# Start of the output phase in the fused Hyena/FNet/RG-LRU layer: first branch product interleaved with the z splits, z splits moved ahead of branch takes, za wait and early-semaphore clears postponed

A Trainium2 kernel in raw Bass, reviewed for correctness before it was run.

## The reference

~~~python
import math
import jax, jax.numpy as jnp
from jax import lax
import numpy as np
D_MODEL = 1024
BATCH = 1
SEQ = 256
DEPTH = 1
DEC_BATCH = 1
DEC_SEQ = 1024
PAST_LEN = 256
GRID_W = 64
EPS = 1e-6
D_HY = 512
HY_SHORT = 3
N_BANDS = 8
FILT_EMB = 1 + 2 * N_BANDS
FILT_HID = 64
DECAY_SLOW = -math.log(1e-2) / 1.5
DECAY_FAST = -math.log(1e-2) / 0.3
D_FN = 512
N_FN_GROUPS = 4
FN_GROUP = D_FN // N_FN_GROUPS
D_RG = 1024
N_RG_BLOCKS = 8
RG_BLOCK = D_RG // N_RG_BLOCKS
RG_CONV = 4
RG_C = 8.0
D_FF = -(-8 * D_MODEL // (3 * 256)) * 256
D_IN = 3 * D_HY + D_FN + 2 * D_RG + 3 * D_MODEL
SPLITS = (3 * D_HY, 3 * D_HY + D_FN, 3 * D_HY + D_FN + D_RG, 3 * D_HY + D_FN + 2 * D_RG)
kernel_name = 'hybrid_hyena_fnet_rglru_prefix_step'
def rmsnorm(x, g):
    xf = x.astype(jnp.float32)
    y = xf * lax.rsqrt(jnp.mean(xf * xf, axis=-1, keepdims=True) + EPS)
    return (y * g.astype(jnp.float32)).astype(x.dtype)
def depthwise_conv(x, w, b, pad_l, pad_r):
    L = x.shape[1]
    xp = jnp.pad(x, ((0, 0), (pad_l, pad_r), (0, 0)))
    out = b
    for k in range(w.shape[0]):
        out = out + xp[:, k:k + L] * w[k]
    return out
def hyena_filters(L, fw1, fb1, fw2, fb2, fw3, ffreq):
    f32 = jnp.float32
    t = jnp.arange(L, dtype=f32) / L
    ang = 2.0 * math.pi * t[:, None] * jnp.arange(1, N_BANDS + 1, dtype=f32)
    feats = jnp.concatenate([t[:, None], jnp.sin(ang), jnp.cos(ang)], axis=-1)
    freq = ffreq.astype(f32)
    h = jnp.sin(freq * (feats @ fw1.astype(f32) + fb1.astype(f32)))
    h = jnp.sin(freq * (h @ fw2.astype(f32) + fb2.astype(f32)))
    h = (h @ fw3.astype(f32)).reshape(L, 2, 2, D_HY)
    deltas = jnp.linspace(DECAY_SLOW, DECAY_FAST, D_HY, dtype=f32)
    h = h * jnp.exp(-t[:, None] * deltas)[:, None, None, :]
    fwd = h[:, :, 0]
    bwd = h[1:, :, 1][::-1]
    k = jnp.concatenate([fwd, jnp.zeros((1, 2, D_HY), f32), bwd], axis=0)
    k = k * lax.rsqrt(jnp.sum(k * k, axis=0, keepdims=True) + EPS)
    return jnp.fft.rfft(k, axis=0)
def fft_conv(z, kf):
    L = z.shape[1]
    zf = jnp.fft.rfft(z, n=2 * L, axis=1)
    return jnp.fft.irfft(zf * kf, n=2 * L, axis=1)[:, :L]
def hyena_branch(u, conv_w, conv_b, kf, bias):
    u = depthwise_conv(u, conv_w, conv_b, HY_SHORT // 2, HY_SHORT - 1 - HY_SHORT // 2).astype(jnp.float32)
    v, x1, x2 = jnp.split(u, 3, axis=-1)
    bias = bias.astype(jnp.float32)
    z = x1 * (fft_conv(v, kf[:, 0]) + bias[0] * v)
    z = x2 * (fft_conv(z, kf[:, 1]) + bias[1] * z)
    return z
def fnet_branch(u):
    B, L, _ = u.shape
    g = u.astype(jnp.float32).reshape(B, L, N_FN_GROUPS, FN_GROUP)
    return jnp.real(jnp.fft.fft2(g, axes=(1, 3), norm='ortho')).reshape(B, L, D_FN)
def _lin_combine(e1, e2):
    a1, b1 = e1
    a2, b2 = e2
    return a1 * a2, a2 * b1 + b2
def rglru_scan(x, w_r, b_r, w_i, b_i, lam, h0, reverse, reset):
    f32 = jnp.float32
    B, L, _ = x.shape
    xb = x.reshape(B, L, N_RG_BLOCKS, RG_BLOCK)
    r = jax.nn.sigmoid(jnp.einsum('blnc,ncd->blnd', xb, w_r.astype(f32)).reshape(B, L, D_RG) + b_r.astype(f32))
    i = jax.nn.sigmoid(jnp.einsum('blnc,ncd->blnd', xb, w_i.astype(f32)).reshape(B, L, D_RG) + b_i.astype(f32))
    log_a = -RG_C * r * jax.nn.softplus(-lam.astype(f32))
    a = jnp.exp(log_a)
    mult = jnp.sqrt(-jnp.expm1(2.0 * log_a))
    if reset:
        mult = mult.at[:, L - 1 if reverse else 0].set(1.0)
    A, Bc = lax.associative_scan(_lin_combine, (a, mult * (i * x)), axis=1, reverse=reverse)
    h = Bc + A * h0[:, None, :]
    final = h[:, 0] if reverse else h[:, -1]
    return h, final
def trunk_layer(x, mod, rg_h0, reset, lp):
    (n1, n2, w_in, hcw, hcb, fw1, fb1, fw2, fb2, fw3, ffreq, hbias, w_a, w_b,
     rcw, rcb, wr, br, wi, bi, lam, w_c, w_o, w_gu, w_down) = lp
    dt = x.dtype
    L = x.shape[1]
    sh1, sc1, g1, sh2, sc2, g2 = jnp.split(mod[:, None, :].astype(dt), 6, axis=-1)
    h = rmsnorm(x, n1) * (1 + sc1) + sh1
    u = h @ w_in
    u_hy, u_fn, u_rx, u_ry, u_g = jnp.split(u, SPLITS, axis=-1)
    kf = hyena_filters(L, fw1, fb1, fw2, fb2, fw3, ffreq)
    y_a = hyena_branch(u_hy, hcw, hcb, kf, hbias).astype(dt) @ w_a
    y_b = fnet_branch(u_fn).astype(dt) @ w_b
    xr = depthwise_conv(u_rx, rcw, rcb, RG_CONV // 2, RG_CONV - 1 - RG_CONV // 2).astype(jnp.float32)
    h_f, s_f = rglru_scan(xr, wr[0], br[0], wi[0], bi[0], lam[0], rg_h0[:, 0], False, reset)
    h_b, s_b = rglru_scan(xr, wr[1], br[1], wi[1], bi[1], lam[1], rg_h0[:, 1], True, reset)
    y_c = ((h_f + h_b).astype(dt) * jax.nn.gelu(u_ry)) @ w_c
    ga, gb, gc = jnp.split(jax.nn.sigmoid(u_g), 3, axis=-1)
    x = x + g1 * ((ga * y_a + gb * y_b + gc * y_c) @ w_o)
    h = rmsnorm(x, n2) * (1 + sc2) + sh2
    gt, up = jnp.split(h @ w_gu, 2, axis=-1)
    x = x + g2 * ((jax.nn.silu(gt) * up) @ w_down)
    return x, jnp.stack([s_f, s_b], axis=1)
def setup_inputs(seed: int = 0) -> dict:
    key = jax.random.key(seed)
    ks = iter(jax.random.split(key, 48))
    def nrm(shape, scale):
        return jax.random.normal(next(ks), shape, jnp.float32) * scale
    D = D_MODEL
    lam_u = jax.random.uniform(next(ks), (DEPTH, 2, D_RG), jnp.float32, 0.9, 0.999)
    return {
        'x_prompt': nrm((BATCH, SEQ, D), 1.0),
        'x_sample': nrm((DEC_BATCH, DEC_SEQ, D), 1.0),
        'c': nrm((DEC_BATCH, D), 1.0),
        'state_rglru': nrm((DEC_BATCH, DEPTH, 2, D_RG), 0.5),
        'c_ctx': nrm((D,), 1.0),
        'norm1_g': 1.0 + nrm((DEPTH, D), 0.02),
        'norm2_g': 1.0 + nrm((DEPTH, D), 0.02),
        'w_ada': nrm((DEPTH, D, 6 * D), 0.5 * D ** -0.5),
        'b_ada': nrm((DEPTH, 6 * D), 0.01),
        'w_in': nrm((DEPTH, D, D_IN), D ** -0.5),
        'hy_conv_w': nrm((DEPTH, HY_SHORT, 3 * D_HY), HY_SHORT ** -0.5),
        'hy_conv_b': nrm((DEPTH, 3 * D_HY), 0.01),
        'hy_f_w1': nrm((DEPTH, FILT_EMB, FILT_HID), FILT_EMB ** -0.5),
        'hy_f_b1': nrm((DEPTH, FILT_HID), 0.1),
        'hy_f_w2': nrm((DEPTH, FILT_HID, FILT_HID), FILT_HID ** -0.5),
        'hy_f_b2': nrm((DEPTH, FILT_HID), 0.1),
        'hy_f_w3': nrm((DEPTH, FILT_HID, 4 * D_HY), FILT_HID ** -0.5),
        'hy_f_freq': 1.0 + nrm((DEPTH, FILT_HID), 0.1),
        'hy_bias': nrm((DEPTH, 2, D_HY), 0.1),
        'w_a': nrm((DEPTH, D_HY, D), D_HY ** -0.5),
        'w_b': nrm((DEPTH, D_FN, D), D_FN ** -0.5),
        'rg_conv_w': nrm((DEPTH, RG_CONV, D_RG), RG_CONV ** -0.5),
        'rg_conv_b': nrm((DEPTH, D_RG), 0.01),
        'rg_wr': nrm((DEPTH, 2, N_RG_BLOCKS, RG_BLOCK, RG_BLOCK), RG_BLOCK ** -0.5),
        'rg_br': nrm((DEPTH, 2, D_RG), 0.01),
        'rg_wi': nrm((DEPTH, 2, N_RG_BLOCKS, RG_BLOCK, RG_BLOCK), RG_BLOCK ** -0.5),
        'rg_bi': nrm((DEPTH, 2, D_RG), 0.01),
        'rg_lam': jnp.log(lam_u) - jnp.log1p(-lam_u),
        'w_c': nrm((DEPTH, D_RG, D), D_RG ** -0.5),
        'w_o': nrm((DEPTH, D, D), D ** -0.5),
        'w_gu': nrm((DEPTH, D, 2 * D_FF), D ** -0.5),
        'w_down': nrm((DEPTH, D_FF, D), D_FF ** -0.5),
        'final_g': 1.0 + nrm((D,), 0.02),
    }
def reference(x_prompt, x_sample, c, state_rglru, c_ctx, norm1_g, norm2_g, w_ada, b_ada, w_in,
              hy_conv_w, hy_conv_b, hy_f_w1, hy_f_b1, hy_f_w2, hy_f_b2, hy_f_w3, hy_f_freq, hy_bias,
              w_a, w_b, rg_conv_w, rg_conv_b, rg_wr, rg_br, rg_wi, rg_bi, rg_lam, w_c, w_o,
              w_gu, w_down, final_g):
    xp = x_prompt
    xs = x_sample
    ctx_states = []
    for l in range(DEPTH):
        lp = (norm1_g[l], norm2_g[l], w_in[l], hy_conv_w[l], hy_conv_b[l], hy_f_w1[l], hy_f_b1[l],
              hy_f_w2[l], hy_f_b2[l], hy_f_w3[l], hy_f_freq[l], hy_bias[l], w_a[l], w_b[l],
              rg_conv_w[l], rg_conv_b[l], rg_wr[l], rg_br[l], rg_wi[l], rg_bi[l], rg_lam[l],
              w_c[l], w_o[l], w_gu[l], w_down[l])
        mod_ctx = jax.nn.silu(c_ctx[None, :]) @ w_ada[l] + b_ada[l]
        mod_lat = jax.nn.silu(c) @ w_ada[l] + b_ada[l]
        xp, st = trunk_layer(xp, mod_ctx, jnp.zeros((xp.shape[0], 2, D_RG), jnp.float32), True, lp)
        ctx_states.append(st)
        xs, _ = trunk_layer(xs, mod_lat, state_rglru[:, l].astype(jnp.float32), False, lp)
    y_prompt = rmsnorm(xp, final_g)
    y_sample = rmsnorm(xs, final_g)
    new_state_rglru = jnp.stack(ctx_states, axis=1).astype(x_prompt.dtype)
    return (y_prompt, y_sample, new_state_rglru)
_drawn_inputs = setup_inputs
def setup_inputs(seed=0):
    import zlib
    import numpy as np
    out = dict(_drawn_inputs(seed))
    spreads = {}
    factors = {'state_rglru': 8.0,
     'norm1_g': 3.687,
     'norm2_g': 8.0,
     'rg_br': 29.325,
     'rg_bi': 26.166,
     'final_g': 7.554,
     'rg_conv_b': 6.258}
    for name, (base, spread) in spreads.items():
        noise = np.random.default_rng([zlib.crc32(name.encode()), seed]).standard_normal(out[name].shape)
        drawn = base * np.exp(spread * noise) if base else spread * noise
        out[name] = __import__('jax').numpy.asarray(drawn.astype(out[name].dtype))
    for name, factor in factors.items():
        out[name] = (out[name] * factor).astype(out[name].dtype)
    return out
~~~

## The kernel before

This version passed the check below.

Parts that the change does not touch are left out, as marked.

~~~python
import math
from contextlib import ExitStack
import numpy as np
import concourse.bass as bass
from concourse import mybir
F32 = mybir.dt.float32
F32R = mybir.dt.float32r
ALU = mybir.AluOpType
ACT = mybir.ActivationFunctionType
AX_X = mybir.AxisListType.X
P = 128
D = 1024
KD = D // P
LAT, CTX = 1024, 256
T = LAT + CTX
NL, NC = LAT // P, CTX // P
NT = NL + NC
PIECES = [(0, 512, 0), (512, 1024, 0), (1024, 1280, 1)]
SEQS = [(0, LAT, 0), (LAT, T, 1)]
D_HY = 512
CH = D_HY // P
D_FF = 2816
FF = D_FF // P
EPS = 1e-6
RG_C = 8.0
FILT_EMB, FILT_HID = 17, 64
FH = 9 + 3
PAD_LAT, PAD_CTX, PAD_T = 2, 2 + LAT + 2, 2 + LAT + 2 + CTX + 2
HALF_GROUPS = 24
ADA_FIRST = 8
ROWS_FIRST = ADA_FIRST // 2
QUAD, QUADS = 32, 4
U_BY_ACT = [n < 2 * KD and n % KD in (1, 3, 5) for n in range(3 * KD)]
def u_made(n, by_act):
    return U_BY_ACT[:n + 1].count(by_act)
HALF_TILES = ((0, 1, 4, 5, 8, 9), (2, 3, 6, 7, 8, 9))
HALF_T = 6 * P
HALF_PIECES = [(0, 512), (512, HALF_T)]
FIRST_MIX = 3
MIX_BANKS = 5
V_N1, V_N2, V_FG, V_BADA = 0, KD, 2 * KD, 3 * KD
V_HY = V_BADA + 48
V_LAM = V_HY + 64
V_HB = V_LAM + 2 * KD
V_SEL = V_HB + 8
V_ALL = V_SEL + 2
R_MATS = 512
R_CONV, R_CONVB, R_BR, R_BI, R_ST = 0, 4, 5, 7, 9
R_VECS = 11
TILES_L1, TILES_L2, TILES_L3 = 16, 16, 24
TILES_A, TILES_C, TILES_O = 4, 8, 8
# ... lines 52 to 54 left out
MIX_TILES = OUT_TILE0 + 2 * TILES_A + TILES_C + TILES_O
OUT_BANKS = 4
OUT_ORDER = [list(range(KD)), list(range(KD)), list(range(1, KD)) + [0]]
NORM_AT = {2: (0,), 3: (1, 2), 4: (3, 4), 5: (5, 6), 6: (7, 8)}
UNITS = FF
HALF = 512
KH = KD // 2
DOWN_TILE0 = MIX_TILES + 2 * UNITS
N_TILES = DOWN_TILE0 + FF
DOWN_FIRST, DOWN_STEP = 2, 4
DOWN_GROUPS = [list(range(0, DOWN_FIRST))] + [list(range(d, d + DOWN_STEP)) for d in range(DOWN_FIRST, FF, DOWN_STEP)]
ACT_ROWS = 8
RAW_SLOTS = 3
END_BANKS = 4
TWO_PI = [6.28125, 0.0019353071795864769]
ROUND = 1.5 * 2.0 ** 23
PI_BELOW = 3.1415925
SCRATCH = [("hy_s", (16, P, T)), ("k_s", (8, P, 2 * FH * P)), ("gate_s", (24, P, T)), ("za_s", (CH, P, T)),
           ("zb_s", (CH, P, T)), ("zc_s", (KD, P, T)), ("act_s", (FF, P, T)),
           ("x1_s", (P, T))]
COS = [math.cos(math.pi * k / 8) for k in range(5)]
SIN = [math.sin(math.pi * k / 8) for k in range(5)]
# ... lines 77 to 241 left out
HAS_IMAG = [1 <= q <= 7 or q == 10 for q in range(FH)]
IMAG_AT = {q: (19 if q == 10 else 11 + q) for q in range(FH) if HAS_IMAG[q]}
SINGLES = (0, 8, 9, 11)
PAIRS = [(2, 4), (6, 10), (1, 3), (5, 7)]
BLOCKS = [((0, 2, 4, 6), slice(0, 8, 2)), ((8, 9, 10, 11), slice(8, 12)), ((1, 3, 5, 7), slice(1, 8, 2))]
def build_program(nc, dr):
    ctx = ExitStack()
    with ctx:
        def sem(name):
            return ctx.enter_context(nc.semaphore(name))
        def sb(stack, name, shape, dt=F32):
            return stack.enter_context(nc.sbuf_tensor(name, shape, dt))
# ... lines 254 to 279 left out
        banks = ctx.enter_context(nc.psum_tensor("ps", [P, 8 * 512], F32))
# ... lines 281 to 437 left out
        def early(name):
            early_sems.append(early_stack.enter_context(nc.semaphore(name)))
# ... lines 440 to 530 left out
        FILT_UNIT = (0, 1, 2, 3)
        SQUARES_UNIT = 4
        ROW_UNIT = tuple(range(5, 5 + ROWS_FIRST))
        TURN_UNIT = 5 + ROWS_FIRST
# ... lines 535 to 542 left out
        NORM_BANKS = (1, 2, 3)
        LAST = UNITS - 1
        LAST_GROUP = len(DOWN_GROUPS) - 1
        BANK_A, BANK_B, BANK_C, BANK_D, BANK_CG, BANK_CU = 0, 1, 2, 3, 7, 4
        DIFF = V_HY
        END_SUM = (ps[7][:, 0:8], ps[7][:, 8:16], ps[7][:, 16:20])
        END_RSTD = (ps[4][:, 0:512], ps[5][:, 0:512], ps[6][:, 0:256])
# ... lines 550 to 568 left out
        Z_ORDER = [2, 3, 0, 1] + list(range(4, 16))
# ... lines 570 to 577 left out
        LAST_INVERSE = (u3.bank(14 + 13), u3.nth(CH - 1, 14 + 13) + 1)
# ... lines 579 to 587 left out
        def _(sp):
            def load_tile(t, slot):
                sp.dma_start(w_raw[slot][:], stream[t]).then_inc(raw_in[slot], 16)
            def load_ahead(t, slot):
                sp.wait_ge(split_done, t + 1)
                load_tile(t + 2, slot)
            sp.dma_start(feats[:], dr["feats"]).then_inc(filt1_in, 16)
# ... lines 595 to 643 left out
            sp.dma_start(dr["hy_s"][0], hout[0][:]).then_inc(hy_stored[0], 16)
            with sp.Fori(0, 7) as i:
                l1_pass(i, False)
            l1_pass(7, True)
# ... lines 648 to 678 left out
            def load_z(n, src):
                buf, loaded, _, splits = raw_z(n)
                if splits:
                    sp.wait_ge(z_split, splits)
                sp.dma_start(buf[:], src).then_inc(loaded, 16)
            def load_side(n, src):
# ... lines 685 to 694 left out
            def store_gate(c, j):
                for b in range(3):
                    sp.wait_ge(proj_free[b], 6 * c + (L3_TILE0 + j + 2))
                sp.dma_start(dr["gate_s"][6 * c + j], g_st[:]).then_inc(gate_stored, 16)
            def l3_pass(c, first, last):
                t = 6 * c + L3_TILE0
                for order in range(2):
                    load_ahead(t + 3 * order, 3 * order % 2)
                    store_gate(c, 3 * order)
                    if first and order == 0:
                        sp.wait_ge(zc_ready, KD + 1)
                        sp.wait_ge(zc_stored, 16 * KD + 16)
                        sp.dma_start(dr["zc_s"][KD - 1], g_ry[1][:]).then_inc(zc_stored, 16)
                        sp.dma_start(dr["state_out"], fin[:]).then_inc(y_stored, 16)
                        sp.wait_ge(zc_stored, 16 * (2 + KD))
                    sp.wait_ge(z_ready, 2 * c + (order + 1))
                    sp.dma_start(x_b[:], dr["hy_s"][c + (4 + 4 * order)]).then_inc(xg_in, 16)
                    sp.dma_start(hy_k[:], dr["k_s"][c + 4 * order]).then_inc(k_in, 16)
                    if order == 1 and not last:
                        sp.dma_start(v_b[:], dr["hy_s"][c + 1]).then_inc(v_in, 16)
                    if order == 1 and last:
                        load_z(2, dr["zb_s"][2])
                        load_z(3, dr["zb_s"][3])
                    for g in range(3):
                        j = 3 * order + g
                        if g:
                            load_ahead(t + j, j % 2)
                            store_gate(c, j)
                        if last and order == 1 and g == 1:
                            sp.wait_ge(y_ready, 4 * CH)
                            for n in range(2):
                                load_z(n, dr["zb_s"][n])
                            sp.wait_ge(mix_done[LAST_INVERSE[0]], LAST_INVERSE[1])
                            for n in range(2):
                                load_side(n, gate_src[n])
                sp.wait_ge(z_ready, 2 * c + 3)
                sp.dma_start(dr["za_s"][c], z_b[:]).then_inc(za_stored, 16)
            l3_pass(0, True, False)
            with sp.Fori(1, CH - 1) as c:
                l3_pass(c, False, False)
            l3_pass(CH - 1, False, True)
            sp.wait_ge(za_stored, 16 * (1 + CH))
            sp.wait_ge(gate_stored, 16 * (1 + TILES_L3))
            for used in early_sems:
                sp.sem_clear(used)
            for n in range(4, 12):
                load_z(n, z_src[n])
                if n >= 6:
                    load_side(n - 4, gate_src[n - 4])
                if n % 2:
                    load_ahead(OUT_TILE0 + (n - 5) // 2, (n - 5) // 2 % 2)
            for n in range(12, 16):
                load_z(n, z_src[n])
            for n in range(8):
                load_side(8 + n, gate_src[8 + n])
                load_ahead(OUT_TILE0 + 4 + n, n % 2)
            for n in range(8):
                load_side(16 + n, gate_src[16 + n])
                if n % 2:
                    load_ahead(OUT_TILE0 + 12 + n // 2, n // 2 % 2)
            for m in range(KD):
                sp.wait_ge(m_split, m + 1)
                sp.dma_start(x1[:, m, :], dr["x"][m]).then_inc(x_loaded[m], 16)
                load_ahead(OUT_TILE0 + 16 + m, m % 2)
            def load_unit(j):
                sp.wait_ge(g_split, j + 1)
                sp.wait_ge(s34_made, j + 1)
                sp.dma_start(w_raw[0][:], stream[2 * j + (MIX_TILES + 2)]).then_inc(raw_in[0], 16)
                sp.wait_ge(u_split, j + 1)
                sp.dma_start(w_raw[1][:], stream[2 * j + (MIX_TILES + 3)]).then_inc(raw_in[1], 16)
            def store_act(j):
                sp.wait_ge(acts_made, 3 * j + 3)
                sp.dma_start(dr["act_s"][j], act_v).then_inc(acts_stored, 16)
            sp.wait_ge(s12_split, 1)
            load_tile(MIX_TILES, 0)
            load_tile(MIX_TILES + 1, 1)
            v = 2 * KD + OUT_ORDER[2].index(KD - 1)
            sp.wait_ge(o_free[v % OUT_BANKS], v // OUT_BANKS + 1)
            sp.dma_start(dr["x1_s"], act_v).then_inc(row_stored, 16)
            with sp.Fori(0, LAST) as j:
                load_unit(j)
                store_act(j)
            load_unit(LAST)
            sp.wait_ge(a_done, 3 * LAST + 1)
            sp.wait_ge(acts_stored, 16 * DOWN_FIRST)
            for d, h in enumerate((h_hi, h_lo)):
                raw = h[:, 0:3, 0:HALF].bitcast(F32)
                for k, (a, e, _) in enumerate(PIECES):
# ... lines 783 to 794 left out
            Y_PARTS = ((8,), (4, 8), (2, 4, 6, 8))
            for p, (a, e, _) in enumerate(PIECES):
                for lo, hi in zip((0,) + Y_PARTS[p], Y_PARTS[p]):
                    sp.wait_ge(y_out, KD * p + hi)
                    sp.dma_start(dr["y"][:, lo:hi, a:e], x1[:, lo:hi, a:e]).then_inc(y_stored, 16)
            sp.wait_ge(y_stored, 16 + 16 * sum(len(parts) for parts in Y_PARTS))
        @block.gpsimd
        def _(pool):
# ... lines 803 to 810 left out
            r_done = []
            def split(t, slot, hi, lo):
                pool.wait_ge(raw_in[slot % 2], t * 8 + (16 - 8 * (slot % 2)))
                nc.gpsimd.tensor_tensor(hi[:], w_raw[slot % 2][:], zero_col[:].to_broadcast([P, D]),
                                        ALU.add).then_inc(pool_step, 1)
                pool.wait_ge(pool_step, t + (1 + len(r_done)))
                nc.gpsimd.tensor_tensor(lo[:], w_raw[slot % 2][:], hi[:].bitcast(F32),
                                        ALU.subtract).then_inc(split_done, 1)
            split(0, 0, w_hi[0], w_lo[0])
            split(1, 1, w_hi[1], w_lo[1])
            def tile_pair(m):
                for s in range(2):
                    pool.wait_ge(proj_done[2], 2 * m + s)
                    split(2 * m + s, s, w_hi[s], w_lo[s])
            def split_gates(n):
                pool.wait_ge(rpack_in[n % 2], 32 * (n // 2) + 32)
                if n == 0:
                    pool.wait_ge(proj_done[2], L2_TILE0 + 2)
                else:
                    j = RG_UNIT[(n - 1) % 2] + 11
# ... lines 831 to 835 left out
                nc.gpsimd.tensor_tensor(r_lo[:], r_mats[:], r_hi[:].bitcast(F32), ALU.subtract).then_inc(r_split, 1)
            with pool.Fori(1, L2_TILE0 // 2) as m:
                tile_pair(m)
            for n in range(KD):
# ... lines 840 to 848 left out
            for m in range(TILES_O):
                if m in (1, 2):
                    pool.wait_ge(*branch_done(sum(chunks[:len(chunks) - 2 + m]) - 1, 2))
                split(OUT_TILE0 + len(chunks) + m, m, wo_hi[m], wo_lo[m])
            def halves(raw, hi, lo, made, count):
                nc.gpsimd.tensor_tensor(hi[:], raw[:], zero_col[:].to_broadcast([P, D]), ALU.add).then_inc(pool_hi, 1)
                pool.wait_ge(pool_hi, count)
                nc.gpsimd.tensor_tensor(lo[:], raw[:], hi[:].bitcast(F32), ALU.subtract).then_inc(made, 1)
            def remainder(src, hi, lo, made):
                nc.gpsimd.tensor_tensor(lo, src, hi.bitcast(F32), ALU.subtract).then_inc(made, 1)
            s_flat = s_raw[:, :, :].rearrange("p a c -> p (a c)")
            raw0 = 8 * MIX_TILES
# ... lines 861 to 933 left out
        def _(pe):
            mm = nc.tensor.matmul
            def split_product(out, w_pair, x_pair, first, last, onto=False):
                mm(out, w_pair[0], x_pair[0], start=first, stop=False, skip_group_check=onto)
                mm(out, w_pair[0], x_pair[1], start=False, stop=False, skip_group_check=onto)
                return mm(out, w_pair[1], x_pair[0], start=False, stop=last, skip_group_check=onto)
            def projection(use, ws, xs, cols, made=None, pieces=(0, 1, 2)):
                for b in pieces:
                    a, e, _ = PIECES[b]
                    pe.wait_ge(proj_free[b], use)
                    for k, (w, x) in enumerate(zip(ws, xs)):
                        if made:
                            pe.wait_ge(made, len(xs) * b + k + 1)
                        ins = split_product(ps[b][:, 0:e - a], [w[0][:, cols[k]], w[1][:, cols[k]]],
                                            [x[0][:, a:e], x[1][:, a:e]], k == 0, k == len(ws) - 1)
                    ins.then_inc(proj_done[b], 1)
            h_pairs = [(h_hi[:, k, :], h_lo[:, k, :]) for k in range(KD)]
            def projection_tile(t, slot, made=None, pieces=(0, 1, 2)):
                pe.wait_ge(split_done, t + 1)
                projection(t + 1, [(w_hi[slot], w_lo[slot])] * KD, h_pairs,
                           [slice(k * P, k * P + P) for k in range(KD)], made, pieces)
# ... lines 955 to 1008 left out
            for b, (a, e, _) in enumerate(PIECES):
                mm(ps[b][:, 0:e - a], ones[:],
                   rstd_diag[:, a // P:e // P, :].rearrange("p t m -> p (t m)"),
                   start=True, stop=True).then_inc(proj_done[b], 1)
            row_product(1)
            row_product(2)
# ... lines 1015 to 1098 left out
            def l2_pair(m, first):
                for s in range(2):
                    n = 2 * m + s
                    if not (first and s == 0):
                        projection_tile(2 * n + L2_TILE0, 0)
                    if s == 1:
# ... lines 1105 to 1108 left out
                    for j in range(12):
                        out, done = mix_unit(u2, m, RG_UNIT[s] + j)
                        a, e, _ = PIECES[j % 3]
                        at = slice((j // 3) * P, (j // 3 + 1) * P)
                        split_product(out[:, 0:e - a], [r_hi[:, at], r_lo[:, at]],
                                      [xr_hi[:, a:e], xr_lo[0][:, a:e] if a < LAT else xr_lo[1][:, a - LAT:e - LAT]],
                                      True, True).then_inc(done, 1)
                    if s == 0:
                        fnet_channels(m)
            l2_pair(0, True)
            with pe.Fori(1, KD // 2) as m:
                l2_pair(m, False)
            def l3_half(c, order, first, last):
# ... lines 1122 to 1148 left out
                projection_tile(t + 2, slot, pieces=(1,))
                pe.wait_ge(y_ready, 4 * c + (2 * order + 1))
                out, done = mix_unit(u3, c, j0 + 9)
                for s, q in enumerate(SINGLES):
                    o = out[:, s * P:(s + 1) * P]
                    mm(o, hy_z[:, q, :], inv[:, q, 1, :], start=True, stop=False)
                    ins = mm(o, hy_z[:, FH + q, :], inv[:, q, 0, :], start=False, stop=True)
                ins.then_inc(done, 1)
                for j, pair in enumerate(PAIRS):
                    if j == 2:
                        projection_tile(t + 2, slot, pieces=(2,))
                        pe.wait_ge(y_ready, 4 * c + (2 * order + 2))
                    out, done = mix_unit(u3, c, j0 + 10 + j)
                    for s, q in enumerate(pair):
                        o = out[:, s * 256:(s + 1) * 256]
                        mm(o, hy_z[:, q, :], inv[:, q, 1:3, :], start=True, stop=False)
                        ins = mm(o, hy_z[:, FH + q, :], inv[:, q, 0:2, :], start=False, stop=True)
                    ins.then_inc(done, 1)
                if not last:
                    projection_tile(t + 3, 1 - slot, pieces=(0, 1))
            l3_half(0, 0, True, False)
            l3_half(0, 1, False, False)
            with pe.Fori(1, CH - 1) as c:
                for order in range(2):
                    l3_half(c, order, False, False)
            l3_half(CH - 1, 0, False, False)
            l3_half(CH - 1, 1, False, True)
            def branch_product(other, nth, ws, xs, cols):
                bank0, done, free = (3, other_done, other_free) if other else (0, proj_done, proj_free)
                for b, (a, e, _) in enumerate(PIECES):
                    pe.wait_ge(free[b], nth if other else nth + use0)
                    for k, (w, x) in enumerate(zip(ws, xs)):
                        ins = split_product(ps[bank0 + b][:, 0:e - a], [w[0][:, cols[k]], w[1][:, cols[k]]],
                                            [x[0][:, a:e], x[1][:, a:e]], k == 0, k == len(ws) - 1)
                    ins.then_inc(done[b], 1)
            z2_pairs = [(z2_hi[:, k, :], z2_lo[:, k, :]) for k in range(4)]
            def narrow_tiles(first_tile, first_use):
                with pe.Fori(0, 2) as m:
                    for s in range(2):
                        pe.wait_ge(split_done, 2 * m + (first_tile + s + 1))
                        for q in range(2):
                            branch_product(q, 2 * m + (first_use // 2 + s), [(w_hi[s], w_lo[s])] * 4, z2_pairs,
                                           [slice((4 * q + k) * P, (4 * q + k + 1) * P) for k in range(4)])
            def wide_tile(t, nth, slot):
                pe.wait_ge(split_done, t + 1)
                branch_product(slot, nth, [(w_hi[slot], w_lo[slot])] * KD, h_pairs,
                               [slice(k * P, k * P + P) for k in range(KD)])
            pe.wait_ge(z_split, 4)
            for b in range(3):
                pe.wait_ge(mix_free[b], out_base[b])
            narrow_tiles(OUT_TILE0, 0)
            pe.wait_ge(z_split, 12)
            with pe.Fori(0, 4) as m:
                for s in range(2):
                    wide_tile(2 * m + (OUT_TILE0 + 4 + s), m + 4, s)
            pe.wait_ge(z_split, 16)
            narrow_tiles(OUT_TILE0 + 12, 16)
            def norm2_sum(p):
                a, e, _ = PIECES[p]
                b = NORM_BANKS[p]
                if p < 2:
                    pe.wait_ge(other_free[b], 12)
                pe.wait_ge(mix_free[b], out_base[b])
                pe.wait_ge(sq_summed, (KD - 1) * (p + 1))
                mm(mix(b)[:, 0:e - a], ones[:], sq_sum[p], start=True, stop=True).then_inc(mix_done[b], 1)
            for p, (a, e, _) in enumerate(PIECES):
                for i, m in enumerate(OUT_ORDER[p]):
                    v = KD * p + i
                    b = v % OUT_BANKS
                    if p == 0:
                        pe.wait_ge(split_done, OUT_TILE0 + 16 + m + 1)
                    if v < 3:
                        pe.wait_ge(proj_free[v], use0 + 12)
                    elif v == 3:
                        pe.wait_ge(other_free[0], 12)
                    else:
                        pe.wait_ge(o_free[b], v // OUT_BANKS)
                    for k in range(KD):
                        if v == 0:
                            pe.wait_ge(m_split, k + 1)
                        ins = split_product(ps[b][:, 0:e - a],
                                            [w[m][:, k * P:(k + 1) * P] for w in (wo_hi, wo_lo)],
                                            [h_hi[:, k, a:e], h_lo[:, k, a:e]], k == 0, k == KD - 1)
                    ins.then_inc(o_done[b], 1)
                    if p and i == 2 - p:
                        norm2_sum(p - 1)
            def product(bank, w, at, xs, start, done, made=None):
                for i in range(KH):
                    if made:
                        pe.wait_ge(made, i + 1)
                    cols = slice(at + i * P, at + (i + 1) * P)
                    ins = split_product(ps[bank][:, 0:HALF], [w[0][:, cols], w[1][:, cols]], xs[i],
                                        start and i == 0, i == KH - 1, not start)
                ins.then_inc(done, 1)
            def context_product(bank, w, done, first):
                for k in range(KD):
                    if first:
                        pe.wait_ge(h2_ready, KD + k + 1)
                    cols = slice(k * P, (k + 1) * P)
                    ins = split_product(ps[bank][:, 0:CTX], [w[0][:, cols], w[1][:, cols]],
                                        [h_hi[:, k, LAT:T], h_lo[:, k, LAT:T]], k == 0, k == KD - 1)
                ins.then_inc(done, 1)
            W_G, W_U, W_S12, W_S34 = (w_hi[0], w_lo[0]), (u_hi, u_lo), (w_hi[1], w_lo[1]), (s34_hi, s34_lo)
            def context(j, first=False):
                if not first:
                    pe.wait_ge(cg_silu, j)
                context_product(BANK_CG, W_G, cg_done, first)
                pe.wait_ge(u_split, j + 1)
                if not first:
                    pe.wait_ge(cu_used, j)
                context_product(BANK_CU, W_U, cu_done, False)
            def up_unit(j, first=False):
# ... lines 1261 to 1281 left out
                product(BANK_A, W_S12, HALF, T2, False, a_done, t2_ready if first else None)
                if not first:
                    context(j)
                else:
# ... lines 1286 to 1346 left out
        def _(act):
# ... lines 1348 to 1355 left out
            def take_proj(use, b):
                act.wait_ge(proj_done[b], use + 1)
                return ps[b], proj_free[b]
            act.wait_ge(cvec_in, 16)
# ... lines 1360 to 1388 left out
            take_row(0)
            act.wait_ge(proj_done[2], 1)
            fn(rstd_ctx, ps[2][:, 0:CTX], ACT.Copy).then_inc(proj_free[2], 1)
            take_row(1)
            act.wait_ge(arg_ready, 2)
# ... lines 1394 to 1419 left out
            def conv_base(tile, s):
                act.wait_ge(hy_stored[s], 8 * tile + (16 - 8 * s))
                act.wait_ge(proj_done[0], tile + 2)
                act.wait_ge(proj_done[1], tile + 2)
                fn(hout[s][:, 0:LAT], banks[:, 0:LAT], ACT.Identity, bias=vec[:, bass.ds(4 * tile + (V_HY + 3), 1)],
                   scale=vec[:, bass.ds(4 * tile + (V_HY + 1), 1)]).then_inc(hy_base, 1)
                act.wait_ge(vec_in, 16)
                act.wait_ge(proj_done[2], tile + 2)
                fn(hout[s][:, LAT:T], ps[2][:, 0:CTX], ACT.Identity, bias=vec[:, bass.ds(4 * tile + (V_HY + 3), 1)],
                   scale=vec[:, bass.ds(4 * tile + (V_HY + 1), 1)]).then_inc(hy_base, 1)
# ... lines 1430 to 1540 left out
            def conv_first_tap(n, s, loads):
                act.wait_ge(rpack_in[s], loads)
                act.wait_ge(xr_used, n)
                for b in range(3):
                    act.wait_ge(proj_free[b], 2 * n + (L2_TILE0 + 2))
                for a, e, seq in SEQS:
                    at = (PAD_CTX if seq else PAD_LAT) - 2
# ... lines 1548 to 1611 left out
            for n in range(4, 16):
                if n == 4:
                    for b in range(3):
                        act.wait_ge(proj_done[b], use0)
                if n == 12:
                    for b in range(3):
# ... lines 1618 to 1660 left out
            ROUND_AT = {3: ((round_b22, 0), (round_t1, 0)), 4: ((round_b22, 1), (round_t1, 1)),
                        5: ((round_t2, 0), (round_t3, 0)), 6: ((round_t2, 1), (round_t3, 1))}
            for p, (a, e, _) in enumerate(PIECES):
                for i, m in enumerate(OUT_ORDER[p]):
# ... lines 1665 to 1677 left out
                    if p == 2:
                        if i == 1:
                            norm2_root(1)
                        if i == 2:
                            act.wait_ge(s12_made, 1)
                            wo_free(2)
                            own(fn(w_hi[1][:, 0:HALF], w_raw[1][:, HALF:D], ACT.Copy))
                            fn(w_hi[1][:, HALF:D], w_raw[0][:, 0:HALF], ACT.Copy).then_inc(s12_rounded, 1)
                        for made, k in ROUND_AT.get(i, ()):
                            made(k)
# ... lines 1688 to 1711 left out
            def round_s12(j):
                act.wait_ge(s12_made, j + 1)
                fn(w_hi[1][:], s_flat, ACT.Copy).then_inc(s12_rounded, 1)
            def gate_context(j):
                act.wait_ge(cg_done, j + 1)
# ... lines 1717 to 1755 left out
            def act_round_first(d):
# ... lines 1757 to 1759 left out
                act.wait_ge(row_loaded[d], 48)
                fn(hi[:, 0:LAT].rearrange("p (a c) -> p a c", a=2), raw[:, 0:2, :], ACT.Copy).then_inc(ahi_ready, 1)
                fn(hi[:, LAT:T], raw[:, 2, 0:CTX], ACT.Copy).then_inc(ahi_ready, 1)
            for d in range(DOWN_FIRST):
                act_round_first(d)
# ... lines 1765 to 1813 left out
        def _(dve):
# ... lines 1815 to 1823 left out
            def proj_taken(use):
                for b in range(3):
                    dve.wait_ge(proj_free[b], use + 1)
            dve.wait_ge(filt_in, 32)
            ts(f_bias[:, :], f_vec[:, 0:2], f_vec[:, 2:3], None, ALU.mult).then_inc(f_bias_set, 1)
# ... lines 1829 to 1885 left out
            for p in range(2):
                a, e, _ = PIECES[p]
                dve.wait_ge(proj_done[p], 1)
                for k in range(KD):
                    dve.wait_ge(x_loaded[k], 16)
# ... lines 1891 to 1917 left out
            for p, (a, e, seq) in enumerate(PIECES):
                for k in range(KD + 1):
                    n = KD * p + k
                    if k < KD:
# ... lines 1922 to 1926 left out
                        elif p == 2:
                            if k == 0:
                                dve.wait_ge(proj_free[2], 1)
                            stt(u_t[n % 2][:, 0:e - a], x_in[:, k, a:e], norm_a[:, k, seq:seq + 1], rstd_ctx,
                                ALU.mult, ALU.mult).then_inc(u_ready, 1)
# ... lines 1932 to 2123 left out
            own.restart()
            with dve.Fori(0, KD // 2 - 1) as m:
                l2_pair(m, False)
            l2_pair(KD // 2 - 1, True)
            def split_z(n):
                at = Z_ORDER.index(n)
                if n == 3:
                    dve.wait_ge(z_split, at)
                dve.wait_ge(zhi_ready, at + 1)
                if 4 <= n < 12:
                    hi, lo = h_hi[:, n - 4, :], h_lo[:, n - 4, :]
                else:
                    hi, lo = z2_hi[:, n % 12, :], z2_lo[:, n % 12, :]
                tt(lo, raw_z(n)[0][:], hi.bitcast(F32), ALU.subtract).then_inc(z_split, 1)
            def l3_pass(c, last):
                for order in range(2):
# ... lines 2140 to 2168 left out
                    if last and order == 1:
                        dve.wait_ge(mix_done[LAST_INVERSE[0]], LAST_INVERSE[1])
                        for n in Z_ORDER[0:4]:
                            split_z(n)
                    for j in range(5):
                        mix_taken(u3, c, j0 + 9 + j)
                    b_at = inverse_places(hy_y)
                    inverse_latent(bf, b_at, places(hy_a, P), places(ztok, P))
                    inverse_context(bf, b_at, places(hy_a, P), places(ztok, P, NL))
                    own.settle()
                    dve.wait_ge(xg_in, 32 * c + 16 * (order + 1))
                    if order == 0:
                        dve.wait_ge(v_in, 16 * c + 16)
                        dve.wait_ge(za_stored, 16 * c + 16)
                    y = ztok[:, 0:NT, :].rearrange("p a c -> p (a c)")
                    for a, e, seq in SEQS:
                        at = bass.ds(4 * c + (16 * order + 2 * seq), 1)
                        own.add(stt(z_b[:, a:e], (v_b, z_b)[order][:, a:e], k_bias[:, at], y[:, a:e],
                                    ALU.mult, ALU.add))
                    own.settle()
                    for a, e, seq in SEQS:
                        at = bass.ds(4 * c + (16 * order + 2 * seq), 1)
                        own.add(stt(z_b[:, a:e], z_b[:, a:e], k_scale[:, at], x_b[:, a:e], ALU.mult, ALU.mult))
                    own.settle()
                    dve.sem_inc(z_ready, 1)
                own.restart()
            with dve.Fori(0, CH - 1) as c:
                l3_pass(c, False)
            l3_pass(CH - 1, True)
            def take_branch(job, m):
                dve.wait_ge(side_in[job % 2], 16 * (job // 2 + 1))
                for b, (a, e, _) in enumerate(PIECES):
                    dve.wait_ge(*branch_done(job, b))
                    dst = x1[:, m, a:e] if job < 8 else side[job % 2][:, a:e]
                    tt(dst, branch_bank(job, b)[:, 0:e - a], side[job % 2][:, a:e],
                       ALU.mult).then_inc(branch_free(job, b)[0], 1)
                if job >= 8:
                    for b in range(3):
                        dve.wait_ge(*branch_free(job, b))
                    tt(x1[:, m, :], x1[:, m, :], side[job % 2][:], ALU.add).then_inc(side_used, 1)
            def split_merged(m):
                dve.wait_ge(mhi_ready, m + 1)
                tt(h_lo[:, m, :], x1[:, m, :], h_hi[:, m, :].bitcast(F32), ALU.subtract).then_inc(m_split, 1)
            for n in range(4, 12):
                take_branch(n - 4, n - 4)
                split_z(n)
            for n in range(12, 16):
                split_z(n)
            for m in range(KD):
                if m == 0:
                    for b in range(3):
                        dve.wait_ge(*branch_free(7, b))
                take_branch(8 + m, m)
            for m in range(KD):
                if m == 0:
                    dve.wait_ge(side_used, KD)
                take_branch(16 + m, m)
                if m:
                    split_merged(m - 1)
            split_merged(KD - 1)
            norm_scale(V_N2, 4 * KD)
            tt(vec[:, DIFF:DIFF + KH], mod[:, 3 * KD + KH:4 * KD, 0], mod[:, 3 * KD:3 * KD + KH, 0],
               ALU.subtract).then_inc(shift_diff, 1)
            def add_square(p, i):
                a, e, _ = PIECES[p]
                dve.wait_ge(sq_ready, KD * (p + 1) + i + 1)
                if p or i > 1:
                    dve.wait_ge(sq_summed, (KD - 1) * p + i - 1)
                tt(sq_sum[p], sq_sum[p], sq_o[:, 0:e - a], ALU.add).then_inc(sq_summed, 1)
            def norm2_root(p):
                a, e, _ = PIECES[p]
                b = NORM_BANKS[p]
                dve.wait_ge(mix_free[b], out_base[b] + 1)
                own(nc.vector.reciprocal(mix(b)[:, 0:e - a], mix(b)[:, 0:e - a]))
            def norm2_part(p, k):
                a, e, seq = PIECES[p]
                if k < KD:
                    if p and k >= 2:
                        dve.wait_ge(h2_ready, norm2_count(p, k - 2))
                    stt(norm2_u(p, k), x1[:, k, a:e], norm_a[:, k, seq:seq + 1],
                        mix(NORM_BANKS[p])[:, 0:e - a], ALU.mult, ALU.mult).then_inc(u2_ready, 1)
                if k:
# ... lines 2251 to 2294 left out
            T_AT = {2: ((make_first, 0),), 3: ((make_first, 1),), 4: ((make_second, 0),), 5: ((make_second, 1),),
# ... lines 2296 to 2380 left out
            def act_remainder(d):
                hi, lo = h_hi[:, act_row(d), :].bitcast(F32), h_lo[:, act_row(d), :]
                if d < DOWN_FIRST:
# ... lines 2384 to 2387 left out
                    dve.wait_ge(ahi_ready, split_count(d))
                    tt(lo[:, LAT:T], raw[:, 2, 0:CTX], hi[:, LAT:T], ALU.subtract).then_inc(act_ready, 1)
                else:
                    dve.wait_ge(ahi_ready, split_count(d))
                    tt(lo, act_raw[(d - DOWN_FIRST) % RAW_SLOTS][:], hi, ALU.subtract).then_inc(act_ready, 1)
            def add_down(g, p, m):
                a, e, seq = PIECES[p]
# ... lines 2395 to 2428 left out
            SCALE_AT = {0: (0, 1), 1: (2, 3), 2: (4, 5), 3: (6,), 4: (7,)}
# ... lines 2430 to 2486 left out
def kernel(x_prompt, x_sample, c, state_rglru, c_ctx, norm1_g, norm2_g, w_ada, b_ada, w_in,
# ... lines 2488 to 2523 left out
    arrays = {
# ... lines 2525 to 2532 left out
        "f_w2": np.tile(np.asarray(hy_f_w2)[0], (2, 1)),
        "f_vec": np.tile(np.stack([np.asarray(hy_f_b1)[0], np.asarray(hy_f_b2)[0], np.asarray(hy_f_freq)[0]], axis=1),
# ... lines 2535 to 2546 left out
    dr = {k: nc.dram_tensor(f"in_{k}", v.shape, F32, kind="ExternalInput").ap() for k, v in arrays.items()}
    for name, shape in (("y", (P, KD, T)), ("state_out", (P, KD, 2))):
        dr[name] = nc.dram_tensor(f"out_{name}", shape, F32, kind="ExternalOutput").ap()
    for name, shape in SCRATCH:
        dr[name] = nc.dram_tensor(f"scratch_{name}", shape, F32).ap()
# ... lines 2552 to 2557 left out
~~~

## The change

The change shortens the idle stretch between the last Hyena inverse and the branch projections. PE no longer waits for all four z tiles of the first branch; a new `first_unit` walks the contraction in the outer loop over three banks and waits for one more split before each step. SP loads z tiles 4 to 11 and gates 2 to 7 before it waits for the last `za_s` store and clears the early semaphores, because only tiles 12 to 15 come from `za_s`. DVE splits each next z tile before it takes a branch result, so the wide products find their operands sooner.

~~~diff
--- before.py
+++ after.py
@@ -732,18 +732,18 @@
             l3_pass(0, True, False)
             with sp.Fori(1, CH - 1) as c:
                 l3_pass(c, False, False)
             l3_pass(CH - 1, False, True)
-            sp.wait_ge(za_stored, 16 * (1 + CH))
             sp.wait_ge(gate_stored, 16 * (1 + TILES_L3))
-            for used in early_sems:
-                sp.sem_clear(used)
             for n in range(4, 12):
                 load_z(n, z_src[n])
                 if n >= 6:
                     load_side(n - 4, gate_src[n - 4])
                 if n % 2:
                     load_ahead(OUT_TILE0 + (n - 5) // 2, (n - 5) // 2 % 2)
+            sp.wait_ge(za_stored, 16 * (1 + CH))
+            for used in early_sems:
+                sp.sem_clear(used)
             for n in range(12, 16):
                 load_z(n, z_src[n])
             for n in range(8):
                 load_side(8 + n, gate_src[8 + n])
@@ -1181,10 +1181,30 @@
                         ins = split_product(ps[bank0 + b][:, 0:e - a], [w[0][:, cols[k]], w[1][:, cols[k]]],
                                             [x[0][:, a:e], x[1][:, a:e]], k == 0, k == len(ws) - 1)
                     ins.then_inc(done[b], 1)
             z2_pairs = [(z2_hi[:, k, :], z2_lo[:, k, :]) for k in range(4)]
+            def first_unit():
+                pe.wait_ge(split_done, OUT_TILE0 + 1)
+                for b in range(3):
+                    pe.wait_ge(proj_free[b], use0)
+                for k, (hi, lo) in enumerate(z2_pairs):
+                    pe.wait_ge(z_split, k + 1)
+                    for b, (a, e, _) in enumerate(PIECES):
+                        cols = slice(k * P, (k + 1) * P)
+                        ins = split_product(ps[b][:, 0:e - a], [w_hi[0][:, cols], w_lo[0][:, cols]],
+                                            [hi[:, a:e], lo[:, a:e]], k == 0, k == 3)
+                        if k == 3:
+                            ins.then_inc(proj_done[b], 1)
             def narrow_tiles(first_tile, first_use):
-                with pe.Fori(0, 2) as m:
+                if not first_use:
+                    first_unit()
+                    branch_product(1, 0, [(w_hi[0], w_lo[0])] * 4, z2_pairs,
+                                   [slice((4 + k) * P, (5 + k) * P) for k in range(4)])
+                    pe.wait_ge(split_done, first_tile + 2)
+                    for q in range(2):
+                        branch_product(q, 1, [(w_hi[1], w_lo[1])] * 4, z2_pairs,
+                                       [slice((4 * q + k) * P, (4 * q + k + 1) * P) for k in range(4)])
+                with pe.Fori(0 if first_use else 1, 2) as m:
                     for s in range(2):
                         pe.wait_ge(split_done, 2 * m + (first_tile + s + 1))
                         for q in range(2):
                             branch_product(q, 2 * m + (first_use // 2 + s), [(w_hi[s], w_lo[s])] * 4, z2_pairs,
@@ -1192,9 +1212,8 @@
             def wide_tile(t, nth, slot):
                 pe.wait_ge(split_done, t + 1)
                 branch_product(slot, nth, [(w_hi[slot], w_lo[slot])] * KD, h_pairs,
                                [slice(k * P, k * P + P) for k in range(KD)])
-            pe.wait_ge(z_split, 4)
             for b in range(3):
                 pe.wait_ge(mix_free[b], out_base[b])
             narrow_tiles(OUT_TILE0, 0)
             pe.wait_ge(z_split, 12)
@@ -2209,10 +2228,10 @@
             def split_merged(m):
                 dve.wait_ge(mhi_ready, m + 1)
                 tt(h_lo[:, m, :], x1[:, m, :], h_hi[:, m, :].bitcast(F32), ALU.subtract).then_inc(m_split, 1)
             for n in range(4, 12):
+                split_z(n)
                 take_branch(n - 4, n - 4)
-                split_z(n)
             for n in range(12, 16):
                 split_z(n)
             for m in range(KD):
                 if m == 0:
~~~

## The check

The check is the build for the chip, then a run in the instruction-level simulator with its race detector on. The run must end, and the outputs must be finite and agree with the reference within bounds. The ways it can end:

A. it passes
B. a data race: two accesses to the same memory (SBUF, PSUM or DRAM) that nothing orders, a PSUM bank conflict among them
C. a semaphore race: a wait that different increments can meet, or an increment or clear that is not ordered with a wait and can change what the wait sees
D. deadlock or hang: instructions wait on each other for ever, whether the build finds the cycle, the simulator stops, or the run times out
E. NaN or inf turns up in an output or on the way
F. wrong values: finite, but they differ from the reference by more than the check allows
G. a read of memory that was never written or still holds another tile's data, or an access out of bounds
H. the build refuses the kernel: no space, an operand or instruction that the hardware rules do not allow, or a check of the builder such as low-precision accumulation
I. the chip stops the program with an error

## The review, before the run

**1. z2_hi / z2_lo in `first_unit` (least trusted).**
ACT writes `z2_hi`. DVE writes `z2_lo` in `split_z`, at `z2_lo[:, n % 12, :]`, and raises `z_split` by one. PE reads both.

The old order was `pe.wait_ge(z_split, 4)` before any read, which is independent of the split order. The new order is `pe.wait_ge(z_split, k + 1)` before reading `z2_pairs[k]`, with `z2_pairs` in natural order 0, 1, 2, 3.

DVE does not split in natural order. It runs `for n in Z_ORDER[0:4]: split_z(n)` with `Z_ORDER = [2, 3, 0, 1] + ...`, and ACT's count follows the same order (`dve.wait_ge(zhi_ready, at + 1)`, `at = Z_ORDER.index(n)`). With numbers:
- k=0 waits for 1. Slot 2 is ready; PE reads slot 0, which is written at count 3.
- k=1 waits for 2. Slots 2 and 3 are ready; PE reads slot 1, written at count 4.
- k=2 waits for 3 and reads slot 2: safe.
- k=3 waits for 4 and reads slot 3: safe.

So the first two steps read `z2_lo[:, 0]` and `z2_lo[:, 1]` with nothing from `z_split` after their writes. The same holds for `z2_hi`, since count 1 implies only `zhi_ready` of 1.

Could another wait cover it?
- `split_done >= OUT_TILE0 + 1` is Pool's weight split, whose tile SP loads during the last l3 pass.
- `proj_free[b] >= use0` is the release of the last gate projection.
- `mix_free[b] >= out_base[b]` covers the last inverse units. It would help if DVE raised it after its four splits. In DVE, `mix_taken(u3, c, j0 + 9 + j)` does follow the splits, but it names no destination and sits beside `proj_taken`, which only waits. The banks therefore appear to be released by ACT, which gives no edge to DVE's splits.

The definition of `mix_taken` is not shown; this is the one way out. The purpose of the change, to overlap PE with the splits, also implies that `mix_free` arrives before the fourth split.

**2. z_b and the postponed `za_stored` wait.**
The last `za_s` store reads `z_b`, and loads 4 to 11 plus most of `take_branch` 0 to 7 may now run before it ends. This is unsafe only if a raw z buffer, `x1` or `side` shares `z_b`'s bytes, and that layout is hidden. For DRAM the move is right: n=12..15 are the four `za_s` tiles and still follow the wait.

**3. Early-semaphore clears.**
The clears come later than all early uses, as before. The risk is a later semaphore in the same slot being used before the clear. The new window uses `z_split`, `zhi_ready`, `side_in`, `proj_*`, `other_*`, `raw_in` and `split_done`. In the old code these could already run ahead of the clear. `side_used` begins after `split_z(15)`, hence after the clear. The `loaded` semaphores for n≥4 are not shown.

**4. DVE swap and deadlock.**
`split_z(n)` needs `load_z(n)`. SP issues it after `load_side(n - 5)`, which needs at most job n-7 taken. DVE has finished job n-5 by then. `take_branch(n - 4)` needs `load_side(n - 4)`, issued right after `load_z(n)` for n >= 6 and in the last l3 pass for n = 4 and 5. No cycle.

**5. Counts.**
`first_unit` raises each `proj_done[b]` once, at k=3. `branch_product(1, 0)` and the two calls with nth 1 replace m=0, and `Fori(1, 2)` supplies m=1. The second call with `first_use` 16 still runs `Fori(0, 2)`. Totals are unchanged.

**6. PSUM.**
The three interleaved groups sit in three different banks. Each has `start` only at k=0 and `stop` at k=3, so no group clears another's written bits. Safe under the Trainium skill's page on PSUM, which makes a start clear only its own bank. Column slices and shapes match the old product.

**7. Numerics.**
The addition order over k is the same, so with correct operands the results match.

A race detector should report PE's read of slot 0 against ACT's or DVE's write. Without one, stale z values would give wrong values.

Chances: A 8%, B 78%, C 4%, D 2%, E 1%, F 3%, G 3%, H 1%, I 0%.
Forecast: B.

## The result

The version read memory that it had not written, or went out of bounds.

~~~text
RuntimeError: Attempt to read data for sbuf tensor z2_hi (id: 109) accessed memory that's potentially conflicting with
  - fwd3 (line 253, 
~~~

## The repair

A later version passed the same check. Against the failing version:

~~~diff
--- before.py
+++ after.py
@@ -1180,25 +1180,26 @@
                     for k, (w, x) in enumerate(zip(ws, xs)):
                         ins = split_product(ps[bank0 + b][:, 0:e - a], [w[0][:, cols[k]], w[1][:, cols[k]]],
                                             [x[0][:, a:e], x[1][:, a:e]], k == 0, k == len(ws) - 1)
                     ins.then_inc(done[b], 1)
             z2_pairs = [(z2_hi[:, k, :], z2_lo[:, k, :]) for k in range(4)]
             def first_unit():
                 pe.wait_ge(split_done, OUT_TILE0 + 1)
                 for b in range(3):
                     pe.wait_ge(proj_free[b], use0)
-                for k, (hi, lo) in enumerate(z2_pairs):
-                    pe.wait_ge(z_split, k + 1)
+                for i, k in enumerate(Z_ORDER[0:4]):
+                    pe.wait_ge(z_split, i + 1)
+                    hi, lo = z2_pairs[k]
+                    cols = slice(k * P, (k + 1) * P)
                     for b, (a, e, _) in enumerate(PIECES):
-                        cols = slice(k * P, (k + 1) * P)
                         ins = split_product(ps[b][:, 0:e - a], [w_hi[0][:, cols], w_lo[0][:, cols]],
-                                            [hi[:, a:e], lo[:, a:e]], k == 0, k == 3)
-                        if k == 3:
+                                            [hi[:, a:e], lo[:, a:e]], i == 0, i == 3)
+                        if i == 3:
                             ins.then_inc(proj_done[b], 1)
             def narrow_tiles(first_tile, first_use):
                 if not first_use:
                     first_unit()
                     branch_product(1, 0, [(w_hi[0], w_lo[0])] * 4, z2_pairs,
                                    [slice((4 + k) * P, (5 + k) * P) for k in range(4)])
                     pe.wait_ge(split_done, first_tile + 2)
                     for q in range(2):
                         branch_product(q, 1, [(w_hi[1], w_lo[1])] * 4, z2_pairs,
~~~

## Why

**The fault.** `first_unit` pairs a count with the wrong slot:

`for k, (hi, lo) in enumerate(z2_pairs):` followed by `pe.wait_ge(z_split, k + 1)`.

`z2_pairs` is in slot order 0, 1, 2, 3. DVE raises `z_split` in another order: `for n in Z_ORDER[0:4]: split_z(n)`, with `Z_ORDER = [2, 3, 0, 1] + list(range(4, 16))`. For these n, `split_z` works on slot `n % 12`, so count 1 stands for slot 2, count 2 for slot 3, count 3 for slot 0 and count 4 for slot 1.

`split_z` also waits with `dve.wait_ge(zhi_ready, at + 1)`, where `at` is the place in `Z_ORDER`. Count 1 therefore vouches for one rounded high half, that of slot 2.

PE's four steps come out as:
- k=0: waits for 1, reads slot 0, which is vouched for at 3.
- k=1: waits for 2, reads slot 1, vouched for at 4.
- k=2: waits for 3, reads slot 2: safe.
- k=3: waits for 4, reads slot 3: safe.

The old line `pe.wait_ge(z_split, 4)` held for any order of splitting. The change removed it.

**The message.** `split_product` starts with `mm(out, w_pair[0], x_pair[0], ...)`, and here `x_pair[0]` is a slice of `z2_hi`. That is why the tool names `z2_hi` and not `z2_lo`. The bytes PE read were still held to belong to `fwd3`, another tensor lying on the same SBUF bytes. Line 253 in the message is the `return stack.enter_context(nc.sbuf_tensor(name, shape, dt))` of the helper `sb`. By the message, the high half of that slot had not yet been written, so the simulator refused the read. The other waits in front of the read (`split_done`, `proj_free`, `mix_free`) did not hold PE back long enough.

**The repair.** `for i, k in enumerate(Z_ORDER[0:4]):`, `pe.wait_ge(z_split, i + 1)` and `hi, lo = z2_pairs[k]` make PE walk the slots in the order of the count: 1 with slot 2, 2 with slot 3, 3 with slot 0, 4 with slot 1. Each read then follows the split of its own slot. This cures the fault, because the missing order is now there.

`i == 0, i == 3` and `if i == 3:` belong to the repair as well. With the tests left on `k`, the start flag would fall on the third step and discard the first two partial sums, and `proj_done` would rise after the second step (not run). `cols` stays tied to `k`, so weight columns and z slot still match. Moving the `cols` line out of the inner loop has no effect.

The repaired version keeps the later `za_stored` wait and clears on SP, the swap of `split_z` and `take_branch` on DVE, and the peeled first trip of `narrow_tiles`. It passed, so those are not the cause. The four terms are now added in another order, and the result stayed within bounds.

**What is not settled.** The message is cut off, so it does not say which slot or which piece was read. Slot 0 in the first piece is the first such read in code order. The address shared by `fwd3` and `z2_hi`, and the ACT lines that write the first four slots, are left out.

## On a chip

Yes, it could do harm: the code leaves PE free to multiply whatever bytes lie in slots 0 and 1, and the first branch product would then be silently wrong whenever PE gets ahead of ACT or DVE. The Trainium skill, in "Trainium Architecture — The Big Picture", says the engines run in parallel and that unsynchronised access to the same memory is a real hazard; no chip run is shown.

## The review in hindsight

The review named the cause exactly, down to the table of counts against slots, but chose B and gave G 3%. The step that decided the cause was comparing `z_split, k + 1` with `Z_ORDER`.

The step that missed the letter is its end: "A race detector should report PE's read of slot 0 against ACT's or DVE's write. Without one, stale z values would give wrong values." The second of these sentences assumed the slots already held some z value. It did not ask what the bytes hold before count 3.

The visible code suggests the answer. `for n in Z_ORDER[0:4]` is the first filling of the four slots in the printed lines, and n = 12 to 15 reuse them only later. A read ahead of a first write meets bytes that are unwritten or another tensor's, which is what ending G describes; here the simulator refused the read. That `fwd3` lies there could not be read from the printed lines.

Its doubt about `mix_free` was rightly resolved against that wait. Its doubts about `z_b` and the early clears were closed by the repaired version, which keeps both moves and passed.

## What to carry to other kernels

When one wait for a full count is broken into a wait per step, write down which slot each count value stands for, taken from the producer's own order, and compare it with the slot the consumer reads at that step. A full-count wait hides a producer that works out of natural order; a per-step wait does not. If the consumer is then reordered, move the start flag, the stop flag and the completion signal to the step number. To forecast the symptom, ask whether the early read precedes the buffer's first write: the complaint may then be about an earlier tensor's bytes rather than a race.
